# A change to a kernel

A Trainium2 kernel in raw Bass. Each change is traced through the code before it is run; then its result is given, and at the end why.

## The inputs

From the reference program:

~~~python
D_MODEL = 1024
BATCH = 1
SEQ = 1024
DEPTH = 1
M_HEADS = 4
M_V_DIM = 128
M_QK_DIM = 64
M_CHUNK = 64
A_HEADS = 8
A_HEAD_DIM = 64
WINDOWS = (128, 512, 2048)
DILATIONS = (1, 4, 16)
ROT_DIM = A_HEAD_DIM // 4
ROPE_THETA = 500000.0
MIX_WIDTH = M_HEADS * M_V_DIM + A_HEADS * A_HEAD_DIM
IN_SPLITS = (M_HEADS * M_QK_DIM, M_HEADS * M_QK_DIM, M_HEADS * M_V_DIM, M_HEADS * M_V_DIM,
             4 * M_HEADS, A_HEADS * A_HEAD_DIM, A_HEADS * A_HEAD_DIM, A_HEADS * A_HEAD_DIM)
IN_COLS = sum(IN_SPLITS)
D_FF = 2816
N_MOD = 9
HALF_STEP = 0.5
EPS = 1e-6
NEG_INF = -1e30
DEPTH_2 = 2
HEAD_DIM = 64
ATTN_W = D_MODEL // 2
N_Q_HEADS = ATTN_W // HEAD_DIM
N_KV_HEADS = N_Q_HEADS // 4
GQA_GROUP = N_Q_HEADS // N_KV_HEADS
KV_W = N_KV_HEADS * HEAD_DIM
CONV_W = D_MODEL // 4
CONV_HEADS = CONV_W // HEAD_DIM
CONV_K = 3
FFT_W = D_MODEL // 4
FFT_GROUP_DIM = 64
FFT_GROUPS = FFT_W // FFT_GROUP_DIM
MIX_W = ATTN_W + CONV_W + FFT_W
IN_W = sum(IN_SIZES)
GRID_W = 64
def setup_inputs(seed=0):
    out = dict(first_inputs(seed))
    for name, value in second_inputs(seed + 1).items():
        if name != "x":
            out[name + "_2"] = value
    return out
def setup_inputs(seed=0):
    import zlib
    import numpy as np
    out = dict(_drawn_inputs(seed))
    spreads = {}
    factors = {'g_ffn1': 8.0,
     'g_mix': 7.952,
     'g_q': 8.0,
     'g_k': 8.0,
     'g_mh': 51.436,
     'g_ffn2': 8.0,
     'g_final': 2.763,
     'b_ada_2': 8.0,
     'q_gain_2': 8.0,
     'k_gain_2': 8.0,
     'ln_b_2': 3.898}
    for name, (base, spread) in spreads.items():
        noise = np.random.default_rng([zlib.crc32(name.encode()), seed]).standard_normal(out[name].shape)
        drawn = base * np.exp(spread * noise) if base else spread * noise
        out[name] = __import__('jax').numpy.asarray(drawn.astype(out[name].dtype))
    for name, factor in factors.items():
        out[name] = (out[name] * factor).astype(out[name].dtype)
    return out
~~~

## The kernel

This version passes the check below. Parts that the changes do not touch are left out, as marked.

~~~python
from contextlib import ExitStack
import numpy as np
import concourse.bass as bass
from concourse import mybir
F32 = mybir.dt.float32
F32R = mybir.dt.float32r
ALU = mybir.AluOpType
ACT = mybir.ActivationFunctionType
AX = mybir.AxisListType
P = 128
S = 1024
D = 1024
# ... lines 13 to 28 left out
M_HEADS, M_QK, M_V = 4, 64, 128
A_HEADS, A_DIM = 8, 64
ROWS = 36
# ... lines 32 to 58 left out
    def mark(self, *event):
        self.count += self.step
        self.value[event] = self.count
        self.latest[self.owner] = (self.sem, self.count)
        return self.sem, self.step
    def at(self, *event):
        if self.dry:
            return self.sem, self.value.get(event, 1)
        return self.sem, self.value[event]
    def now(self):
        return self.sem, self.count
class Idle:
    def then_inc(self, sem, n):
        return self
    def wait_ge(self, sem, n):
        return self
# ... lines 75 to 82 left out
        self.full = psum[:, 2 * i:2 * i + 2, :].rearrange("p a b -> p (a b)")
        self.half = [psum[:, 2 * i + h, :] for h in range(2)]
class Pairs:
    def __init__(self, psum):
        self.pairs = [Pair(psum, i) for i in range(4)]
        self.of, self.place = {}, {}
# ... lines 89 to 91 left out
    def wait_for(self, e, banks):
        waits = []
        for b in banks:
            if self.until[b] is not None and self.until[b] not in waits:
                waits.append(self.until[b])
        for before, which in waits:
            e.wait_ge(*before.at(*which))
    def take(self, e, key, emptied, *event):
        self.turn += self.turn % 2
        while self.turn // 2 % 4 in self.kept:
            self.turn += 2
        i = self.turn // 2 % 4
        self.turn += 2
        self.wait_for(e, (2 * i, 2 * i + 1))
        return self.over(i, key, emptied, *event)
    def over(self, i, key, emptied, *event):
        self.until[2 * i] = self.until[2 * i + 1] = (emptied, event)
        self.of[key], self.place[key] = self.pairs[i], i
# ... lines 110 to 117 left out
        self.of[key] = self.pairs[b // 2].half[b % 2]
# ... lines 119 to 125 left out
        self.of[key] = self.pairs[b // 2].half[b % 2]
# ... lines 127 to 138 left out
        self.at, self.due = 0, []
# ... lines 140 to 146 left out
        for part in range(parts_of(tag)):
# ... lines 148 to 269 left out
def memory(nc, ctx):
    t = Box()
    def sb(name, shape, dt, scope):
        return scope.enter_context(nc.sbuf_tensor(name, shape, dt))
    def rings(name, n, shape, dt, scope):
        return [sb(f"{name}{i}", shape, dt, scope) for i in range(n)]
# ... lines 276 to 287 left out
    t.one = sb("one", [P, 1], F32, ctx)
# ... lines 289 to 296 left out
    def gap(name, size, scope):
        sb(f"{name}_gap", [P, size // 4], F32, scope)
# ... lines 299 to 303 left out
    for n in (1, 2):
        f = t.ffn[n] = Box()
        with ExitStack() as sc:
            back = halves(f"h{n}b", sc)
# ... lines 308 to 342 left out
    m = t.proj1 = Box()
    with ExitStack() as hs:
# ... lines 345 to 347 left out
        with ExitStack() as sc:
            m.li, m.lf, m.t1, m.b, m.M, m.nm = [sb(f"ml_row_{n}", [ROWS, S], F32, sc)
                                                for n in ("li", "lf", "t1", "b", "M", "nm")]
            m.mrow = sb("ml_m", [ROWS, 16], F32, sc)
            m.dec = sb("ml_dec", [ROWS, ST], F32, sc)
            m.dex = sb("ml_decx", [ROWS, ROWS, ST], F32, sc)
            m.QA = sb("ml_QA", [P, S], F32, sc)
            m.QB = sb("ml_QB", [P, S], F32, sc)
        with ExitStack() as sc:
            gap("a", 32 * 1024, sc)
            m.norm = Box()
            m.norm.kept = None
            m.norm.t = rings("nm_t", 4, [P, HALF], F32, sc)
            m.norm.r, m.norm.u = norm_tiles("nm", sc)
        gap("rope1", 50 * 1024, hs)
        m.st = [sb("p1b_o", [P, S], F32, hs), t.sq]
# ... lines 364 to 378 stand in the diff
        gap("ml_2", 512, sc)
        m.hs = rings("ml_hs", 2, [P, ST, M_V], F32, sc)
        m.dn = rings("ml_den", 2, [P, 12], F32, sc)
        m.ss = sb("ml_ss", [P, 3, ST], F32, sc)
        m.mo = rings("ml_mo", 2, [P, S], F32, sc)
        m.E.append([sb(f"ml_E1{d}", [P, ST, P], F32, sc) for d in range(2)])
        m.st = rings("ml_o", 2, [P, S], F32, sc)
        gap("ml_3", 4 * 1024 - 192, sc)
        m.colsA = sb("ml_colsA", [P, ST, P], F32, sc)
# ... lines 388 to 416 left out
        a.sums = sb(f"{name}_sums", [P, A_HEADS * ST], F32, scope)
# ... lines 418 to 435 left out
    for l in range(2):
# ... lines 437 to 469 left out
        with ExitStack() as ma:
            m.mixa = split(f"mix2a{l}", [P, 4, S], ma)
            def fourier_tiles(sc, m=m, l=l):
# ... lines 473 to 478 left out
                m.row = sb(f"fo{l}_row", [P, 2, P], F32, sc)
                gap(f"fo{l}", 35 * 1024, sc)
# ... lines 481 to 484 left out
            m.t = rings(f"mix2{l}_t", 4, [P, S], F32, ma)
            m.w = [split(f"out2{l}_w0", [P, BLK], ma)]
            m.mixb = split(f"mix2{l}b", [P, 4, S], ma)
            m.w.append(split(f"out2{l}_w1", [P, BLK], ma))
            m.lng, m.lnb, m.gain = rings(f"lno{l}_row", 3, [P, D], F32, ma)
    return t
def scratch(nc):
    d = Box()
    d.proj = nc.dram_tensor("proj_scratch", [24, P, S], F32).ap()
    d.qk_hi = nc.dram_tensor("qk_hi_scratch", [8, P, S], F32R).ap()
    d.qk_lo = nc.dram_tensor("qk_lo_scratch", [8, P, S], F32R).ap()
# ... lines 496 to 501 stand in the diff
    return d
def build(nc, ins, out):
    with ExitStack() as ctx:
        program_of(nc, ctx, ins, out)
def program_of(nc, ctx, ins, out):
    t, d = memory(nc, ctx), scratch(nc)
    ps = Pairs(t.psum)
    plan = make_plan(ins)
    latest, point, signals = {}, {}, []
    def signal(name, owner, step=1):
        signals.append(Signal(ctx.enter_context(nc.semaphore(name)), owner, step, latest))
        return signals[-1]
    def loaded(name, owner, n):
        return [signal(f"{name}{i}", owner, 16) for i in range(n)]
    def here(me, name):
        point[(me, name)] = latest.get(me, (signals[0].sem, 1))
    def passed(who, name):
        return point.get((who, name), (signals[0].sem, 1))
    tile_done, ada_turned, sum_done = (signal(n, "PE") for n in ("tile_done", "ada_turned", "sum_done"))
    rope_sum, rope_turn, v_turned = (signal(n, "PE") for n in ("rope_sum", "rope_turn", "v_turned"))
# ... lines 522 to 528 stand in the diff
    half_res, mix_hi, copied = (signal(n, "ACT") for n in ("half_res", "mix_hi", "copied"))
    ml_act, conv_act, four_act = (signal(n, "ACT") for n in ("ml_act", "conv_act", "four_act"))
    ln_squares, ln_z, ln_h, ln_hi, x_tok = (signal(n, "ACT") for n in ("ln_squares", "ln_z", "ln_h", "ln_hi", "x_tok"))
    ready, w_done, mod = (signal(n, "DVE") for n in ("ready", "w_done", "mod"))
    norm, scaled, h_lo, gated, a_lo = (signal(n, "DVE") for n in ("norm", "scaled", "h_lo", "gated", "a_lo"))
    x_new, summed, rope_dve, out_lo = (signal(n, "DVE") for n in ("x_new", "summed", "rope_dve", "out_lo"))
    maxed, num_lo, recip, res_done = (signal(n, "DVE") for n in ("maxed", "num_lo", "recip", "res_done"))
    last_scaled, added, t_sums = (signal(n, "DVE") for n in ("last_scaled", "added", "t_sums"))
    mix_lo, ml_dve, conv_dve, four_dve = (signal(n, "DVE") for n in ("mix_lo", "ml_dve", "conv_dve", "four_dve"))
    ln_cols, ln_x, ln_dve, ln_lo, w_gained = (signal(n, "DVE") for n in ("ln_cols", "ln_x", "ln_dve", "ln_lo", "w_gained"))
    og_scaled, og_gated, summed_g = (signal(n, "Pool") for n in ("og_scaled", "og_gated", "summed_g"))
    w_low, heads_lo = (signal(n, "Pool") for n in ("w_low", "heads_lo"))
    halves_in = loaded("halves_joined", "POOL", 2)
    const_in, x_in = signal("const_in", "SP", 16), loaded("x_in", "SP", 2)
# ... lines 543 to 548 stand in the diff
    row_in, gain_stored = signal("row_in", "POOL", 16), signal("gain_stored", "POOL", 16)
    table_in, gates_in, rows_stored = (signal(n, "POOL", 16) for n in ("table_in", "gates_in", "rows_stored"))
    hi_stored, lo_stored = loaded("hi_stored", "POOL", 2), loaded("lo_stored", "POOL", 2)
    st_stored = loaded("st_stored", "POOL", 4)
    q_in, k_in, v_in = loaded("q_in", "POOL", 2), loaded("k_in", "POOL", 2), loaded("v_in", "POOL", 2)
    inv_out, inv_in = loaded("inverse_out", "SP", 2), loaded("inverse_in", "SP", 2)
    q_later, k_later, v_later = loaded("q_later_in", "SP", 2), loaded("k_later_in", "SP", 2), loaded("v_later_in", "SP", 2)
    at_const, at_gate, mo_in = signal("at_const_in", "SP", 16), signal("at_gate_in", "SP", 16), loaded("mo_in", "POOL", 2)
    mix_in, fo_const, fo_stored = loaded("mix_in", "POOL", 4), signal("fo_const_in", "POOL", 16), signal("fo_stored", "POOL", 16)
# ... lines 558 to 570 left out
    def ml_drained(e):
        for h in (1, 2):
            e.wait_ge(*st_stored[h % 2].at("ml", h))
# ... lines 574 to 581 left out
        for part in range(parts_of(tag) if kind == "w" else 0):
# ... lines 583 to 601 left out
    t.mix1.at.mask = t.raw[first_out1 % RAW][:, 0:1920]
# ... lines 603 to 653 left out
    def tensor_program(e):
# ... lines 655 to 728 left out
        def seven_products(n, i):
# ... lines 730 to 745 left out
            def sums(j):
# ... lines 747 to 752 left out
            product(b22, w_sum(0), sums(0), True).then_inc(*tile_done.mark("fifth", n, i))
            e.wait_ge(*copied.at("first", n, i))
            product(b21, w_sum(1), sums(1), False).then_inc(*tile_done.mark("second", n, i))
            product(b11, lambda k: (NS + k) * 256, tokens(0, NS), True)
            e.wait_ge(*added.at("second", n, i))
            product(b21, w_sum(2), sums(2), False).then_inc(*tile_done.mark("third", n, i))
            product(b12, w_sum(3), tokens(1, NS), True)
            e.wait_ge(*copied.at("third", n, i))
            product(b21, lambda k: (NS + k) * 256 + P, sums(3), False).then_inc(*tile_done.mark("block", n_, 0))
# ... lines 762 to 879 left out
        def rows_turn(m):
            for _ in range(6):
                yield
            for n, src in enumerate((m.QA, m.QB)):
                p = ps.take(e, ("rows", n), staged, "rows", n)
                e.wait_ge(*ml_dve.at("rows ready"))
                e.wait_ge(*ml_act.at("rows ready"))
                for c in range(ST):
                    mm = e.transpose(p.full[:, c * P:(c + 1) * P], src[:, c * P:(c + 1) * P], ident)
                mm.then_inc(*ml_pe.mark("rows", n))
                yield
        def proj1():
# ... lines 892 to 935 left out
        def ml_keys(pr):
            m = t.ml
            p = ps.take(e, ("ml k", pr), ml_act, "k", pr)
            e.wait_ge(*ml_qk[2 + pr].at(2 + pr))
            for c in range(ST):
                mm = e.transpose(p.full[:, c * P:(c + 1) * P], m.qk[2 + pr][:, c * P:(c + 1) * P], ident)
            mm.then_inc(*ml_pe.mark("k", pr))
        def ml_early():
# ... lines 944 to 949 left out
            mm.then_inc(*ml_pe.mark("dec"))
        def ml_prepare(h):
            m = t.ml
            i, pr, lo = h % 2, h // 2, 64 * (h % 2)
            part = slice(lo, lo + 64)
            qt, kt = m.qk[pr], m.qk[2 + pr]
# ... lines 956 to 961 left out
            for j0 in (0, 4):
                for dr in range(2):
                    p = ps.take(e, ("ml kv", h, j0, dr), ml_dve, "C", h, j0, dr)
                    e.wait_ge(*ml_act.at("kw", h, dr))
# ... lines 966 to 968 left out
                    for j in range(j0, min(j0 + 4, ST - 1)):
                        c = j if dr == 0 else ST - 1 - j
                        mm = e.matmul(p.full[part, (j % 4) * 256:(j % 4) * 256 + M_V + 1], m.kw[dr][:, c, :],
                                      m.v1[c // 4][:, c % 4, h, :], start=True, stop=True)
                    mm.then_inc(*ml_pe.mark("kv", h, j0, dr))
                    yield
            p = ps.take(e, ("ml s", h), ml_dve, "S", h, 1)
            e.wait_ge(*ml_qk[pr].at(pr))
            for c in range(ST):
                mm = e.matmul(p.full[:, c * P:(c + 1) * P], kt[part, c * P:(c + 1) * P], qt[part, c * P:(c + 1) * P],
                              start=True, stop=True)
            mm.then_inc(*ml_pe.mark("s", h))
            yield
        def ml_outputs(h):
# ... lines 983 to 1004 stand in the diff
            yield
            yield
            p = ps.take(e, ("ml o", h), ml_dve, "out", h)
            ps.keep(("ml o", h))
            e.wait_ge(*ml_dve.at("normed", h))
            for c in range(ST):
                mm = e.transpose(p.full[:, c * P:(c + 1) * P], m.hs[h % 2][:, c, :], ident)
            mm.then_inc(*ml_pe.mark("o", h))
            yield
            ps.give(("ml o", h))
            yield
        def attention(name, mix, kv_of, a, masked, early=()):
            n = A_HEADS * ST
            free = (lambda u: maxed.at(name, "raw", u)) if masked else (lambda u: exped.at(name, u))
            p_s = [ps.take(e, (name, "s", i), maxed if masked else exped, name, *(("raw",) if masked else ()), n - 2 + i)
# ... lines 1020 to 1255 left out
    def scalar_program(e):
# ... lines 1257 to 1265 left out
        def round_weights(n, part):
            if low_by_pool(n):
                return
            if plan[n][0] == "w":
# ... lines 1270 to 1277 left out
                e.wait_ge(*w_sums.at(n))
# ... lines 1279 to 1294 left out
        def square_half(stage, dd, h, acc, place):
            e.wait_ge(*x_new.at(stage, "half", dd, h))
            if dd == 0:
                dst = acc[:, h * HALF:(h + 1) * HALF]
            else:
# ... lines 1300 to 1302 left out
                dst = sqh[j % 2]
            e.activation(dst, t.x[:, dd, h * HALF:(h + 1) * HALF], ACT.Square).then_inc(*squared.mark(stage, dd, h))
# ... lines 1305 to 1311 left out
        def ffn(n):
            f, stage = t.ffn[n], f"ffn{n}"
            ish, stat = (0, "ffn1") if n == 1 else (6, "after mix")
            if n == 1:
                e.wait_ge(*ready.at("eps"))
# ... lines 1317 to 1428 left out
        def rows_work(m, st):
            yield
            e.wait_ge(*ml_dve.at("turned f"))
            e.activation(m.t1[:], m.lf[:], ACT.Abs).then_inc(*ml_act.mark("abs"))
            e.wait_ge(*ml_act.now())
            e.activation(m.t1[:], m.t1[:], ACT.Exp, scale=-1.0).then_inc(*ml_act.mark("exp"))
            e.wait_ge(*ml_act.now())
            e.activation(m.t1[:], m.t1[:], ACT.Ln, bias=t.one[0:ROWS, 0:1]).then_inc(*ml_act.mark("softplus"))
# ... lines 1437 to 1440 left out
            e.wait_ge(*ml_dve.at("row decays"))
            e.activation(m.dec[:], m.dec[:], ACT.Exp).then_inc(*ml_act.mark("dec"))
            for r0, r1, rv in ((0, 32, 1), (32, 36, -1)):
                s_, o_ = slice(r0, r1), slice(64 + r0, 64 + r1)
                for dst, src, rows in ((m.QA, m.t1, o_), (m.QB, m.lf, o_), (m.QB, m.b, s_)):
                    e.activation(dst[rows, ::rv], src[s_, :], ACT.Exp).then_inc(*ml_act.mark("rows ready"))
            yield
            for n in range(2):
                e.wait_ge(*ml_pe.at("rows", n))
# ... lines 1450 to 1452 left out
        def proj1():
# ... lines 1454 to 1501 left out
        def ml_keys(pr):
            e.wait_ge(*ml_pe.at("k", pr))
            e.activation(t.ml.ktok[:, :, pr * P:(pr + 1) * P], ps.of[("ml k", pr)].full.rearrange("p (c k) -> p c k", c=ST),
                         ACT.Identity).then_inc(*ml_act.mark("k", pr))
        def ml_decay(h, dr):
            m, row, E = t.ml, 32 * dr + h, t.ml.E[h % 2][dr]
            e.wait_ge(*ml_masked.at(h, dr))
            if h >= 2:
                e.wait_ge(*ml_pe.at("l", h - 2, dr, 4))
            for c in range(ST):
                e.activation(E[:, c, :], (m.nb[dr] if h else E)[:, c, :], ACT.Exp,
                             bias=m.colsA[:, c, row:row + 1]).then_inc(*ml_act.mark("E", h, dr))
        def ml_weighted(h):
            m = t.ml
            for dr in range(2):
                row = 32 * dr + h
                e.wait_ge(*(ml_pe.at("kv", h - 1, 4, dr) if h else ml_act.now()))
                for c in range(ST):
                    e.activation(m.kw[dr][:, c, :], m.ktok[:, c, h * 64:(h + 1) * 64], ACT.Identity,
                                 scale=m.colsB[:, c, 64 + row:64 + row + 1]).then_inc(*ml_act.mark("kw", h, dr))
        def ml_prepare(h):
            if h % 2 == 0:
                if h:
                    ml_keys(h // 2)
                    e.wait_ge(*ml_act.now())
# ... lines 1527 to 1529 left out
            for dr in range(2):
                if h:
                    ml_decay(h, dr)
                yield
            for _ in range(5):
                yield
        def ml_outputs(h):
# ... lines 1537 to 1545 stand in the diff
            m, i = t.ml, h % 2
# ... lines 1547 to 1553 stand in the diff
                             ACT.Square).then_inc(*ml_act.mark("square", h, f))
            e.wait_ge(*ml_dve.at("mean", h))
            e.activation(m.ss[:, 1, :], m.ss[:, 0, :], ACT.Abs_reciprocal_sqrt,
                         bias=t.eps[:, 0:1]).then_inc(*ml_act.mark("guess", h))
            yield
            yield
            yield
# ... lines 1561 to 1565 left out
        def attention(name, mix, m, tag, masked):
# ... lines 1567 to 1589 left out
            def numerators(u):
# ... lines 1591 to 1594 left out
                e.activation(s[:], s[:] if masked else ps.of[(name, "s", u % 2)].full, ACT.Exp, bias=m[:],
                             scale=-1.0 if masked else 1.0, accum_out=a.sums[:, u:u + 1]).then_inc(*exped.mark(name, u))
# ... lines 1597 to 1641 left out
        def high_tokens(l, j):
# ... lines 1643 to 1645 left out
            for part, dst in enumerate((m.ha, m.hb)):
                src = m.hf[:, part * HALF:(part + 1) * HALF].rearrange("p (k q) -> p k q", k=4)
                e.activation(dst[0][:, :, j * P:(j + 1) * P], src, ACT.Identity).then_inc(*ln_hi.mark(l, j))
# ... lines 1649 to 1800 left out
    def vector_program(e):
# ... lines 1802 to 1835 left out
        def end_chunk(layer, i):
            chunk_before[0] = (layer, i)
            dst = mod_cols(layer, i)
# ... lines 1839 to 1843 left out
            e.tensor_tensor(dst, dst, bias, ALU.add).then_inc(*mod.mark(layer, i))
# ... lines 1845 to 1862 left out
        def modulated(stage, stat, m, h_, gain, ish, isc, h):
# ... lines 1864 to 1869 left out
            ready = norm.now()
            yield
            e.wait_ge(*ready)
            for k in range(KT + 2):
                if k < KT:
                    dst, before = tile_of(m, k, h)
# ... lines 1876 to 2051 left out
        def rows_work(m):
            e.memset(m.QA[:], 0.0).then_inc(*ml_dve.mark("zero A"))
# ... lines 2054 to 2059 left out
            e.wait_ge(*ml_act.at("softplus"))
# ... lines 2061 to 2081 left out
            e.tensor_tensor(T1, mp, M3, ALU.subtract).then_inc(*ml_dve.mark("inter"))
# ... lines 2083 to 2086 left out
            e.tensor_tensor(m.dec[:].unsqueeze(2), m.mrow[:, 0:ST].unsqueeze(2), M3[:, :, P - 1:P],
                            ALU.subtract).then_inc(*ml_dve.mark("row decays"))
            yield
            for r0, r1, rv in ((0, 32, 1), (32, 36, -1)):
                s_ = slice(r0, r1)
                e.tensor_copy(m.QA[s_, ::rv], m.li[s_, :]).then_inc(*ml_dve.mark("rows ready"))
                e.tensor_scalar(m.nm[s_, ::rv], m.M[s_, :], -1.0, None, ALU.mult).then_inc(*ml_dve.mark("minus M"))
            e.wait_ge(*ml_act.at("dec"))
            e.tensor_tensor(m.dex[:], ident[0:ROWS, 0:ROWS].unsqueeze(2).to_broadcast([ROWS, ROWS, ST]),
                            m.dec[:].unsqueeze(1).to_broadcast([ROWS, ROWS, ST]), ALU.mult).then_inc(*ml_dve.mark("decays"))
# ... lines 2097 to 2099 left out
        def proj1():
# ... lines 2101 to 2135 left out
            e.memset(t.ml.C[:, :, 0, :], 0.0).then_inc(*ml_dve.mark("zero C"))
        def ml_early():
            m, p = t.ml, ps.of[("ml dec",)]
            e.wait_ge(*ml_pe.at("dec"))
            for hh in range(M_HEADS):
                for dr in range(2):
                    row, hp = 32 * dr + hh, slice(64 * (hh % 2), 64 * (hh % 2) + 64)
                    e.tensor_copy(m.decB[hp, hh // 2, dr, :], p.full[hp, row * ST:(row + 1) * ST]).then_inc(*ml_dve.mark("dec"))
            for g in range(2):
                e.memset(m.v1[g][:, :, :, M_V:M_V + 1], 1.0).then_inc(*ml_dve.mark("ones"))
        def ml_prepare(h):
            m = t.ml
            i, pr, lo = h % 2, h // 2, 64 * (h % 2)
# ... lines 2149 to 2153 left out
            for j0 in (0, 4):
                for dr in range(2):
                    p = ps.of[("ml kv", h, j0, dr)]
                    e.wait_ge(*ml_pe.at("kv", h, j0, dr))
                    if h >= 2 and j0 == 0:
                        e.wait_ge(*ml_pe.at("i", h - 2, 1, 4))
                    for j in range(j0, min(j0 + 4, ST - 1)):
                        e.wait_ge(*(ml_dve.now() if j != j0 else
                                    ml_dve.at("C", h, 0, dr) if j0 else ml_dve.at("zero C")))
                        e.scalar_tensor_tensor(out=m.C[part, dr, j + 1, :], in0=m.C[part, dr, j, :],
                                               scalar=m.decB[part, pr, dr, j:j + 1],
                                               in1=p.full[part, (j % 4) * 256:(j % 4) * 256 + M_V + 1],
                                               op0=ALU.mult, op1=ALU.add).then_inc(*ml_dve.mark("C", h, j0, dr))
                    yield
            e.wait_ge(*ml_pe.at("s", h))
            for dr in range(2):
                e.wait_ge(*ml_act.at("E", h, dr))
                e.tensor_tensor(m.E[i][dr][:], m.E[i][dr][:], ps.of[("ml s", h)].full.rearrange("p (c t) -> p c t", c=ST),
                                ALU.mult).then_inc(*ml_dve.mark("S", h, dr))
            yield
        def ml_outputs(h):
            m, n = t.ml, 0
            i = h % 2
# ... lines 2177 to 2197 stand in the diff
                        if h == 0 and c0 == 0:
# ... lines 2199 to 2209 stand in the diff
            for f in range(2):
                e.wait_ge(*ml_act.at("square", h, f))
                e.tensor_reduce(m.ss[:, 0, 4 * f:4 * f + 4], sqh[f].rearrange("p (c v) -> p c v", c=4), AX.X,
                                ALU.add).then_inc(*ml_dve.mark("ss", h, f))
            e.wait_ge(*ml_dve.now())
            e.tensor_scalar(m.ss[:, 0, :], m.ss[:, 0, :], 1.0 / M_V, None, ALU.mult).then_inc(*ml_dve.mark("mean", h))
            yield
            r, u, var = m.ss[:, 1, :], m.ss[:, 2, :], m.ss[:, 0, :]
            e.wait_ge(*ml_act.at("guess", h))
# ... lines 2219 to 2224 left out
            e.tensor_tensor(m.hs[i][:], m.hs[i][:], r.unsqueeze(2).to_broadcast([P, ST, M_V]), ALU.mult).then_inc(*ml_dve.mark("normed", h))
            yield
            yield
            e.wait_ge(*ml_pe.at("o", h))
            e.wait_ge(*mo_in[i].at(h))
            if h == 2:
                e.wait_ge(*st_stored[0].at("ml", 0))
            if h == 3:
                e.wait_ge(*st_stored[1].at("ml", 1))
# ... lines 2234 to 2241 left out
        def attention(name, mix, m, tag, masked, early=None):
            n, a, mixa, gated_ = A_HEADS * ST, m.at, m.mixa, not masked
            def maximum(u):
                p, s, least, i = ps.of[(name, "s", u % 2)], a.nu[u % len(a.nu)], a.sm[u % len(a.sm)], u % ST
                e.wait_ge(*scored.at(name, u))
                if masked:
                    if u == 0:
                        e.wait_ge(*at_const.at(name))
                    if u >= len(a.nu):
                        e.wait_ge(*num_turned.at(name, u - len(a.nu), 1))
# ... lines 2252 to 2263 left out
            def inverse_sums(z):
                e.wait_ge(*exped.at(name, 4 * z + 3))
                e.reciprocal(a.inv[:, 4 * z:4 * z + 4], a.sums[:, 4 * z:4 * z + 4]).then_inc(*recip.mark(name, z))
# ... lines 2267 to 2286 left out
                e.scalar_tensor_tensor(out=part, in0=ps.of[(name, "rows")].half[z % 2][64:128, :], scalar=1024.0, in1=part,
                                       op0=ALU.mult, op1=ALU.mult).then_inc(*last_scaled.mark(*event))
# ... lines 2289 to 2344 left out
        def low_tokens(l, j):
            m = t.b2[l]
            e.wait_ge(*ln_hi.at(l, j))
            for part, dst in enumerate((m.ha, m.hb)):
                c = slice(j * P, (j + 1) * P)
                src = m.hf[:, part * HALF:(part + 1) * HALF].rearrange("p (k q) -> p k q", k=4)
                e.tensor_tensor(dst[1][:, :, c], src, dst[0][:, :, c].bitcast(F32), ALU.subtract).then_inc(*ln_lo.mark(l, j))
# ... lines 2352 to 2394 left out
        def gate_weights(l):
            row = t.b2[l].gain[:, HALF:D]
            for i in (2, 3):
# ... lines 2398 to 2401 left out
                e.tensor_tensor(w, w, row.unsqueeze(1).to_broadcast([P, 4, HALF]), ALU.mult).then_inc(*w_gained.mark(n))
# ... lines 2403 to 2459 left out
        def block2(l):
# ... lines 2461 to 2478 left out
            back = slice(S - 1, HALF, -1)
# ... lines 2480 to 2485 left out
            def fold():
                for g in range(2):
# ... lines 2488 to 2490 left out
                    e.tensor_tensor(m.even[:, g, 1:HALF], m.fu[:, g, 1:HALF], m.fu[:, g, back], ALU.add).then_inc(
                        *four_dve.mark("even", l, g))
                    e.tensor_tensor(m.odd[:, g, 1:HALF], m.fu[:, g, 1:HALF], m.fu[:, g, back], ALU.subtract).then_inc(
# ... lines 2494 to 2553 left out
            def gated_results():
                for g in range(2):
                    e.wait_ge(*four_dve.at("back", l, g))
                    e.tensor_tensor(m.fu[:, g, 0:HALF], m.even[:, g, :], m.gf[:, g, 0:HALF], ALU.mult).then_inc(
                        *four_dve.mark("out forth", l, g))
                    e.tensor_tensor(m.fu[:, g, back], m.odd[:, g, 1:HALF], m.gf[:, g, back], ALU.mult).then_inc(
# ... lines 2560 to 2568 left out
        e.memset(t.one[:], 1.0).then_inc(*ready.mark("one"))
        e.memset(t.eps[:, 0:1], EPS).then_inc(*ready.mark("eps rms"))
        e.memset(t.eps[:, 1:2], LN_EPS).then_inc(*ready.mark("eps norm"))
        e.memset(t.eps[:, 2:3], EPS * LN_EPS).then_inc(*ready.mark("eps"))
# ... lines 2573 to 2609 left out
    def gpsimd_program(e):
# ... lines 2611 to 2642 left out
        def proj1():
# ... lines 2644 to 2659 left out
            for kind, b, half in P1B_ORDER:
                out, done = m.st[j % 2], st_stored[j % 2]
                if kind == "gates":
# ... lines 2663 to 2667 left out
                    e.dma_start(m.t1[32:36, :], gate[32:36, :]).then_inc(*gates_in.mark("i back"))
                    e.dma_start(m.lf[0:32, :], gate[64:96, :]).then_inc(*gates_in.mark("f forth"))
                    e.dma_start(m.b[32:36, :], gate[96:100, :]).then_inc(*gates_in.mark("f back"))
# ... lines 2671 to 2687 left out
            fence("mlstm")
            for i in range(j - 2, j):
                e.wait_ge(*st_stored[i % 2].at("p1b", i))
        def causal(h):
            m = t.ml
            for dr in range(2):
                if h == 0 and dr == 0:
# ... lines 2695 to 2709 stand in the diff
                    first_heads("attn1", t.mix1.at)
                e.wait_ge(*ml_dve.at("out", h))
                e.dma_start(d.mix[h], m.st[h % 2][:]).then_inc(*st_stored[h % 2].mark("ml", h))
                if h + 2 < M_HEADS:
                    e.dma_start(m.mo[h % 2][:], d.proj[14 + h]).then_inc(*mo_in[h % 2].mark(h + 2))
        def load_q(name, a, hd):
            i, r = hd % 2, slice(64 * (hd % 2), 64 * (hd % 2) + 64)
            e.dma_start(a.q[i][0:64, :], d.qk_hi[hd // 2][r, :]).then_inc(*q_in[i].mark(name, hd))
            e.dma_start(a.q[i][64:128, :], d.qk_lo[hd // 2][r, :]).then_inc(*q_in[i].mark(name, hd))
        def load_kv(name, a, kv):
            i, r, tile = kv % 2, slice(64 * (kv % 2), 64 * (kv % 2) + 64), 4 + kv // 2
# ... lines 2721 to 2784 left out
        def row(dst, src, *event):
            e.dma_start(dst[:], src.unsqueeze(0).to_broadcast([P, D])).then_inc(*row_in.mark(*event))
        def block2(l):
# ... lines 2788 to 2817 left out
            for j in range(10):
                if j < 8:
                    e.wait_ge(*staged.at(("in2", l, 6 + j)))
                    dst = d.proj[6 + j]
                else:
                    e.wait_ge(*conv_dve.at("out", l, j - 8))
                    dst = d.mix[4 + j - 8]
                e.dma_start(dst, m.st[j % 4][:]).then_inc(*st_stored[j % 4].mark(f"p2b{l}", j))
# ... lines 2826 to 2852 left out
        def ffn(n):
            last = None
            for i in range(2, FF_TILES):
# ... lines 2856 to 2866 left out
                e.tensor_tensor(s1, w21, w22, ALU.add).then_inc(*w_sums.mark(b, 1))
                e.tensor_tensor(s3, w11, w21, ALU.subtract).then_inc(*w_sums.mark(b, 3))
                e.wait_ge(*w_sums.at(b, 1))
                e.tensor_tensor(s2, s1, w11, ALU.subtract).then_inc(*w_sums.mark(b, 2))
                e.wait_ge(*w_sums.now())
                e.tensor_tensor(s4, w12, s2, ALU.subtract).then_inc(*w_sums.mark(b))
# ... lines 2873 to 2883 left out
        row(t.acc, ins["rows"][0], "final")
        block2(0)
        block2(1)
    def sync_program(e):
        issued = [0]
        def weights(upto):
            while issued[0] < min(upto, len(plan)):
                n = issued[0]
                _, src, shape, _ = plan[n]
                dst, (sem, inc) = raw_of(n), (early_in[n] if n < EARLY else w_in[n % RAW]).mark(n)
                if len(shape) == 2:
                    dst = dst.rearrange("p (a b) -> p a b", a=shape[0])
                if n >= EARLY + RAW:
                    e.wait_ge(*split_done(n - RAW))
                e.dma_start(dst, src).then_inc(sem, inc)
                issued[0] += 1
        def first_block(tag):
            return next(n for n, entry in enumerate(plan) if entry[3] == tag)
        def p1b_stored(kind, b, half=0):
            tiles_ = [entry for entry in P1B_ORDER if entry[0] in ("tile", "cols")]
            j = tiles_.index((kind, b, half))
            e.wait_ge(*st_stored[j % 2].at("p1b", j))
        def mlstm():
            m = t.ml
# ... lines 2908 to 2920 stand in the diff
                e.dma_start(m.v1[g][:].rearrange("p c h v -> p (c h) v")[:, :, 0:M_V],
# ... lines 2922 to 2929 stand in the diff
            e.dma_start(t.mix1.at.mask[:], ins["band"]).then_inc(*at_const.mark("attn1"))
            for h in (2, 3):
# ... lines 2932 to 2937 stand in the diff
            i, r = hd % 2, slice(64 * (hd % 2), 64 * (hd % 2) + 64)
            e.wait_ge(*scored.at(name, (hd - 1) * ST - 1))
            e.dma_start(a.q[i][0:64, :].bitcast(F32), d.qk_hi[hd // 2][r, :].bitcast(F32)).then_inc(*q_later[i].mark(name, hd))
            e.dma_start(a.q[i][64:128, :].bitcast(F32), d.qk_lo[hd // 2][r, :].bitcast(F32)).then_inc(*q_later[i].mark(name, hd))
        def later_k(name, a, kv):
            i, r, tile = kv % 2, slice(64 * (kv % 2), 64 * (kv % 2) + 64), 4 + kv // 2
            e.wait_ge(*scored.at(name, (kv - 1) * ST - 1))
# ... lines 2945 to 3025 left out
def shape_constants():
# ... lines 3027 to 3059 left out
    row = np.repeat(np.arange(S // 64, dtype=f), 64)[:, None] * inv2
# ... lines 3061 to 3151 left out
~~~

## The check

Each version is built for the chip and then run in the instruction-level simulator with its race detector on. The run must end, and the outputs must be finite and agree with the reference within bounds. A version can fail by a data race, a semaphore race, a deadlock, NaN or inf, wrong values, a read of memory that it has not written, or a refusal by the build. The simulator fills memory that was never written with NaN and refuses most reads of bytes that still belong to an earlier tile.

## Change 1, to the kernel above

~~~diff
--- before.py
+++ after.py
@@ -364,15 +364,16 @@
         m.h = list(zip(front, halves("hmb", hs)))
     m = t.ml = Box()
     with ExitStack() as sc:
-        m.qk = [sb(f"ml_{n}", [P, S], F32, sc) for n in ("q0", "q1")] + [None, sb("ml_k1", [P, S], F32, sc)]
+        m.qk = [sb(f"ml_{n}", [P, S], F32, sc) for n in ("q0", "q1")] + [None, None]
         m.C = sb("ml_C", [P, 2, ST, M_V + 1], F32, sc)
         m.nb = rings("ml_minus_M", 2, [P, ST, P], F32, sc)
-        gap("ml_0", 32 * 1024 - 28 * 1024 - 64, sc)
+        m.qw = [sb("ml_qw0", [P, S], F32, sc)]
+        m.qk[3] = sb("ml_k1", [P, S], F32, sc)
         m.ktok = sb("ml_ktok", [P, ST, 256], F32, sc)
         m.kw = rings("ml_kw", 2, [P, ST, M_QK], F32, sc)
         m.v1 = rings("ml_v", 2, [P, 4, M_HEADS, M_V + 1], F32, sc)
-        m.num = rings("ml_num", 2, [P, 4, M_V + 1], F32, sc)
-        gap("ml_1", 65 * 1024 + 512 - 60 * 1024 - 128 - 4 * 1024 - 32, sc)
+        m.qw.append(sb("ml_qw1", [P, S], F32, sc))
+        gap("ml_1", 65 * 1024 + 512 - 60 * 1024 - 4 * 1024 - 192, sc)
         m.E = [[sb(f"ml_E0{d}", [P, ST, P], F32, sc) for d in range(2)]]
         m.qk[2] = sb("ml_k0", [P, S], F32, sc)
         m.colsB = sb("ml_colsB", [P, ST, P], F32, sc)
@@ -496,6 +497,7 @@
     d.v = nc.dram_tensor("v_split_scratch", [2, P, ST * 4, P], F32R).ap()
     d.mv = nc.dram_tensor("mv_rows", [P, ST, 512], F32).ap()
     d.ml_nm = nc.dram_tensor("ml_minus_M", [ROWS, S], F32).ap()
+    d.ml_w = nc.dram_tensor("ml_inter", [ROWS, S], F32).ap()
     d.inv = nc.dram_tensor("inverse_sums", [3, A_HEADS * ST, P], F32).ap()
     d.mix = nc.dram_tensor("mix_scratch", [KT, P, S], F32).ap()
     d.gain = nc.dram_tensor("gain_rows", [2, D], F32).ap()
@@ -522,7 +524,7 @@
     scored, num_turned, pv_done = (signal(n, "PE") for n in ("scored", "num_turned", "pv_done"))
     ml_pe, four_pe, sums_row = signal("ml_pe", "PE"), signal("four_pe", "PE"), signal("sums_row", "PE")
     x_turned, z_turned = signal("x_turned", "PE"), signal("z_turned", "PE")
-    ml_masked, w_sums = (signal(n, "Pool") for n in ("ml_masked", "w_sums"))
+    ml_masked, w_sums, ml_scaled = (signal(n, "Pool") for n in ("ml_masked", "w_sums", "ml_scaled"))
     cs_done, w_hi, squared, guessed = (signal(n, "ACT") for n in ("cs_done", "w_hi", "squared", "guessed"))
     h_hi, gate_silu, a_hi, rope_act = (signal(n, "ACT") for n in ("h_hi", "gate_silu", "a_hi", "rope_act"))
     out_hi, staged, exped, num_hi = (signal(n, "ACT") for n in ("out_hi", "staged", "exped", "num_hi"))
@@ -543,6 +545,7 @@
     w_in, early_in = loaded("w_in", "SP", RAW), loaded("w_early_in", "SP", EARLY)
     ml_const, minus_M_in = signal("ml_const_in", "SP", 16), loaded("ml_minus_M_in", "SP", 4)
     ml_qk, ml_v = loaded("ml_qk_in", "SP", 4), loaded("ml_v_in", "SP", 2)
+    w_stored, ml_w_in = signal("ml_inter_stored", "SP", 16), loaded("ml_inter_in", "SP", 4)
     ml_stored3 = signal("ml_last_stored", "SP", 16)
     u_in, g_in, alt_in = loaded("fo_u_in", "POOL", 2), signal("fo_g_in", "POOL", 16), signal("fo_alternating_in", "POOL", 16)
     out_stored = signal("out_stored", "SP", 16)
@@ -983,22 +986,19 @@
             m = t.ml
             i, pr, lo = h % 2, h // 2, 64 * (h % 2)
             part = slice(lo, lo + 64)
-            qt = m.qk[pr]
             for dr in range(2):
                 for c0 in (0, 4):
-                    pl = ps.take(e, ("ml l", h, dr, c0), ml_dve, "num", h, dr, c0)
+                    p = ps.take(e, ("ml l", h, dr, c0), ml_dve, "h", h, dr, c0)
                     e.wait_ge(*ml_dve.at("S", h, dr))
-                    for c in range(c0, c0 + 4):
-                        mm = e.matmul(pl.full[:, (c % 4) * 256:(c % 4) * 256 + M_V + 1], m.E[i][dr][:, c, :],
-                                      m.v1[c // 4][:, c % 4, h, :], start=True, stop=True)
-                    mm.then_inc(*ml_pe.mark("l", h, dr, c0))
-                    pi = ps.take(e, ("ml i", h, dr, c0), ml_dve, "inter", h, dr, c0)
                     e.wait_ge(*ml_dve.at("C", h, 4, dr))
+                    e.wait_ge(*ml_scaled.at(h, dr))
                     for c in range(c0, c0 + 4):
                         j = c if dr == 0 else ST - 1 - c
-                        mm = e.matmul(pi.full[:, (c % 4) * 256:(c % 4) * 256 + M_V + 1], qt[part, c * P:(c + 1) * P],
-                                      m.C[part, dr, j, :], start=True, stop=True)
-                    mm.then_inc(*ml_pe.mark("i", h, dr, c0))
+                        to = p.full[:, (c % 4) * 256:(c % 4) * 256 + M_V + 1]
+                        local = e.matmul(to, m.E[i][dr][:, c, :], m.v1[c // 4][:, c % 4, h, :], start=True, stop=False)
+                        inter = e.matmul(to, m.qw[dr][part, c * P:(c + 1) * P], m.C[part, dr, j, :], start=False, stop=True)
+                    local.then_inc(*ml_pe.mark("l", h, dr, c0))
+                    inter.then_inc(*ml_pe.mark("i", h, dr, c0))
                     yield
         def ml_norm(h):
             m = t.ml
@@ -1537,9 +1537,13 @@
             m, n = t.ml, 0
             for dr in range(2):
                 for c0 in (0, 4):
-                    nu, de = m.num[n % 2], m.dn[n % 2]
-                    e.wait_ge(*ml_dve.at("num", h, dr, c0))
-                    e.activation(de[:, 0:4].unsqueeze(2), nu[:, :, M_V:M_V + 1], ACT.Abs).then_inc(*ml_act.mark("abs", h, dr, c0))
+                    sums = ps.of[("ml l", h, dr, c0)].full.rearrange("p (c v) -> p c v", c=4)[:, :, M_V:M_V + 1]
+                    e.wait_ge(*ml_pe.at("i", h, dr, c0))
+                    if dr:
+                        e.wait_ge(*ml_dve.at("h", h, 0, c0))
+                    elif h:
+                        e.wait_ge(*ml_dve.at("h", h - 1, 1, c0))
+                    e.activation(m.dn[n % 2][:, 0:4].unsqueeze(2), sums, ACT.Abs).then_inc(*ml_act.mark("abs", h, dr, c0))
                     n += 1
                     yield
         def ml_norm(h):
@@ -1547,7 +1551,7 @@
             if h == 0:
                 e.wait_ge(*st_stored[1].at("p1b", 11))
             for f in range(2):
-                e.wait_ge(*ml_dve.at("h", h))
+                e.wait_ge(*ml_dve.at("h", h, 1, 4))
                 if h:
                     e.wait_ge(*ml_dve.at("ss", h - 1, f))
                 e.activation(sqh[f].rearrange("p (c v) -> p c v", c=4), m.hs[i][:, 4 * f:4 * f + 4, :],
@@ -2177,21 +2181,14 @@
             for dr in range(2):
                 row = 32 * dr + h
                 for c0 in (0, 4):
-                    pi3, pl3 = (ps.of[(w, h, dr, c0)].full.rearrange("p (c v) -> p c v", c=4)[:, :, 0:M_V + 1]
-                                for w in ("ml i", "ml l"))
-                    nu, de = m.num[n % 2], m.dn[n % 2]
-                    e.wait_ge(*ml_pe.at("i", h, dr, c0))
-                    e.tensor_tensor(nu[:], pi3, m.colsA[:, c0:c0 + 4, 64 + row:64 + row + 1].to_broadcast([P, 4, M_V + 1]),
-                                    ALU.mult).then_inc(*ml_dve.mark("inter", h, dr, c0))
-                    e.wait_ge(*ml_dve.now())
-                    e.tensor_tensor(nu[:], nu[:], pl3, ALU.add).then_inc(*ml_dve.mark("num", h, dr, c0))
+                    p3 = ps.of[("ml l", h, dr, c0)].full.rearrange("p (c v) -> p c v", c=4)
+                    de = m.dn[n % 2]
                     yield
                     e.wait_ge(*ml_act.at("abs", h, dr, c0))
                     e.tensor_tensor(de[:, 4:8].unsqueeze(2), de[:, 0:4].unsqueeze(2), m.colsB[:, c0:c0 + 4, row:row + 1],
                                     ALU.max).then_inc(*ml_dve.mark("den", h, dr, c0))
                     e.wait_ge(*ml_dve.now())
                     e.reciprocal(de[:, 8:12], de[:, 4:8]).then_inc(*ml_dve.mark("1/den", h, dr, c0))
-                    rb = de[:, 8:12].unsqueeze(2).to_broadcast([P, 4, M_V])
                     dst = m.hs[i][:, c0:c0 + 4, :]
                     e.wait_ge(*ml_dve.now())
                     if dr == 0:
@@ -2199,11 +2196,13 @@
                             e.wait_ge(*st_stored[0].at("p1b", 12))
                         if h >= 2:
                             e.wait_ge(*ml_pe.at("o", h - 2))
-                        e.tensor_tensor(dst, nu[:, :, 0:M_V], rb, ALU.mult).then_inc(*ml_dve.mark("h", h))
+                        e.tensor_tensor(dst, p3[:, :, 0:M_V], de[:, 8:12].unsqueeze(2).to_broadcast([P, 4, M_V]),
+                                        ALU.mult).then_inc(*ml_dve.mark("h", h, dr, c0))
                     else:
-                        e.tensor_tensor(nu[:, :, 0:M_V], nu[:, :, 0:M_V], rb, ALU.mult).then_inc(*ml_dve.mark("back", h))
-                        e.wait_ge(*ml_dve.now())
-                        e.tensor_tensor(dst, dst, nu[:, :, 0:M_V], ALU.add).then_inc(*ml_dve.mark("h", h))
+                        for c in range(4):
+                            e.scalar_tensor_tensor(out=dst[:, c, :], in0=p3[:, c, 0:M_V], scalar=de[:, 8 + c:9 + c],
+                                                   in1=dst[:, c, :], op0=ALU.mult, op1=ALU.add).then_inc(
+                                *ml_dve.mark("h", h, dr, c0))
                     n += 1
         def ml_norm(h):
             m, i = t.ml, h % 2
@@ -2695,15 +2694,28 @@
                     e.wait_ge(*ml_const.at("tabs"))
                 E, table = (m.nb if h else m.E[0])[dr], m.mats[:, (1 + dr) * P:(2 + dr) * P]
                 e.wait_ge(*minus_M_in[2 + dr if h else dr].at(h))
+                if h:
+                    e.wait_ge(*ml_scaled.now())
                 e.tensor_tensor(E[:], E[:], table.unsqueeze(1).to_broadcast([P, ST, P]), ALU.add).then_inc(*ml_masked.mark(h, dr))
+        def weigh_queries(h):
+            m, part = t.ml, slice(64 * (h % 2), 64 * (h % 2) + 64)
+            e.wait_ge(*ml_qk[h // 2].at(h // 2))
+            e.wait_ge(*ml_masked.now())
+            for dr in range(2):
+                e.wait_ge(*ml_w_in[2 * (h % 2) + dr].at(h))
+                e.tensor_tensor(m.qw[dr][part, :], m.qw[dr][part, :], m.qk[h // 2][part, :], ALU.mult).then_inc(
+                    *ml_scaled.mark(h, dr))
         def mlstm():
             m = t.ml
             for h in range(2):
                 e.dma_start(m.mo[h][:], d.proj[12 + h]).then_inc(*mo_in[h].mark(h))
+            weigh_queries(0)
             causal(1)
+            weigh_queries(1)
             for h in range(M_HEADS - 1):
                 if h + 2 < M_HEADS:
                     causal(h + 2)
+                    weigh_queries(h + 2)
                 else:
                     e.wait_ge(*ml_pe.at("kv", M_HEADS - 1, 4, 1))
                     e.wait_ge(*ml_pe.at("l", M_HEADS - 2, 1, 4))
@@ -2908,13 +2920,23 @@
             def minus_M(dst, h, dr, i):
                 e.dma_start(dst[:].rearrange("p a b -> p (a b)"),
                             d.ml_nm[32 * dr + h].unsqueeze(0).to_broadcast([P, S])).then_inc(*minus_M_in[i].mark(h))
+            def inter_rows(h):
+                part = slice(64 * (h % 2), 64 * (h % 2) + 64)
+                for dr in range(2):
+                    if h >= 2:
+                        e.wait_ge(*ml_pe.at("i", h - 2, dr, 4))
+                    e.dma_start(m.qw[dr][part, :], d.ml_w[32 * dr + h].unsqueeze(0).to_broadcast([64, S])).then_inc(
+                        *ml_w_in[2 * (h % 2) + dr].mark(h))
             e.wait_ge(*rows_stored.at("minus M"))
             for dr in range(2):
                 minus_M(m.E[0][dr], 0, dr, dr)
             for j, n in enumerate(("ones", "causal", "anti")):
                 e.dma_start(m.mats[:, j * P:(j + 1) * P], ins["mats"][MAT[n]]).then_inc(*ml_const.mark("tabs"))
+            e.wait_ge(*ml_act.at("rows ready"))
+            e.dma_start(d.ml_w[:, :], t.proj1.QA[64:64 + ROWS, :]).then_inc(*w_stored.mark())
             p1b_stored("tile", 9, 0)
             e.dma_start(m.qk[2][:], d.proj[10]).then_inc(*ml_qk[2].mark(2))
+            e.wait_ge(*w_stored.at())
             e.wait_ge(*ml_pe.at("rows", 1))
             e.wait_ge(*ml_pe.at("dec"))
             for g in range(2):
@@ -2922,8 +2944,10 @@
                             d.mv[:, 4 * g:4 * g + 4, :].rearrange("p c (h v) -> p (c h) v", h=M_HEADS)).then_inc(*ml_v[g].mark(g))
             e.wait_ge(*passed("PE", "mlstm"))
             e.dma_start(m.qk[0][:], d.proj[8]).then_inc(*ml_qk[0].mark(0))
+            inter_rows(0)
             for dr in range(2):
                 minus_M(m.nb[dr], 1, dr, 2 + dr)
+            inter_rows(1)
             for i in (1, 3):
                 e.dma_start(m.qk[i][:], d.proj[8 + i]).then_inc(*ml_qk[i].mark(i))
             e.wait_ge(*w_done.at(first_out1))
@@ -2932,6 +2956,7 @@
                 for dr in range(2):
                     e.wait_ge(*ml_act.at("E", h - 1, dr))
                     minus_M(m.nb[dr], h, dr, 2 + dr)
+                inter_rows(h)
             e.wait_ge(*ml_dve.at("out", M_HEADS - 1))
             e.dma_start(d.mix[M_HEADS - 1], m.st[1][:]).then_inc(*ml_stored3.mark())
         def later_q(name, a, hd):
~~~

### Trace

1. The hunks in order.
 - `memory`: `m.qw[0]` replaces gap `ml_0`, k1 moves behind it, `m.qw[1]` replaces `m.num`, and gap `ml_1` is resized.
 - `scratch`: DRAM `d.ml_w` [36,1024].
 - Signals: `ml_scaled` (Pool), `w_stored`, `ml_w_in[4]` (SP).
 - PE `ml_outputs`: local and inter products accumulate into one pair, released by `"h",h,dr,c0`.
 - ACT: `abs` reads PSUM column 128 of each chunk; the square waits for `"h",h,1,4`.
 - DVE: `num` and `inter` are gone; `h` reads PSUM.
 - Pool: `weigh_queries`, plus a wait in `causal`.
 - SP: store of `QA[64:100]` to `d.ml_w`, a `w_stored` wait, and `inter_rows`.

2. Bytes per partition from the start of the ml scope.
 - New: q0 0, q1 4096, C 8192-16448, nb to 24640, qw0 to 28736, k1 to 32832, ktok to 41024, kw to 45120, v1 (2 x 8256) to 61632, qw1 to 65728, gap 1344 to 67072.
 - Old: ktok at 32768, v1 45056-61568, then num and a gap of 1376.
 - E0 starts at 67072 and no total grows.

3. What lies under these tiles in `proj1`? Lines 345 to 347 are left out. `m.h` pairs `front` with another `halves`, and eight K tiles of 512 fp32, hi and lo, make 32 KiB. That fits the 32 KiB step in the old gap, and it fits E0 being written before the row transposes finish.
 - With li at 32768: lf 36864, t1 40960, b 45056, M 49152, nm 53248, mrow 57344, dec 57408, dex 57440-58592, QA 58592-62688, QB 62688-66784. QB ends below 67072, as E0's early load requires.
 - So v1[1], 53376-61632, covers part of QA, and qw1 covers the rest of QA and part of QB.

4. PSUM accumulation. For c=0 and c=1 the regions are columns 0-128 and 256-384 of one bank. The order is local c0 (`start=True`), inter c0 (`start=False`), local c1 (`start=True`), inter c1. The second start clears the bank's bits, as the Trainium skill's PSUM page states, but chunk 0 has already received both products. Chunks 2 and 3 use the next bank alike. The last local product marks `l`, then the last inter product marks `i`, in issue order. The operands agree: E is [128,128] with v1 [128,129], and qw[part] is [64,128] with C[part] [64,129]. The values hold.

5. Is the weight the same as before? `colsA[..., 64+row]` came from transposing QA row 64+row, `exp(t1)`. `d.ml_w[32*dr+h]` is QA row 64+32*dr+h, already in token order through `::rv`. Multiplying q column by column is the same algebra.

6. Denominators: `abs` waits for `i`, and DVE waits for `abs` before reading the pair, so ACT and DVE do not meet in a bank. Ring `dn[n%2]`: n=2 (dr=1, c0=0) waits for `h(h,0,0)`, the user n=0; the next head's n=0 waits for `h(h-1,1,0)`. For dr=1 the four `scalar_tensor_tensor` have in0 in PSUM and in1 and scalar in SBUF, with only one tensor from PSUM. The `dst` they read was written two steps earlier, behind `ml_dve.now()`. PE takes a pair again only after `h`, which follows `abs`. Closed.

7. Deadlock in Pool and SP. Pool runs weigh(0), causal(1), weigh(1), causal(2), weigh(2), then waits for out(0). SP's `inter_rows(2)` waits for `i(0,dr,4)`, whose own products wait for scaled(0), S(0) and C(0). `inter_rows(3)` waits for `i(1,dr,4)`, which needs scaled(1), already past. On PE a pair waits for an `h` of an earlier step, which needs `abs` of that same earlier step. No cycle appears in the printed lines.

8. Semaphores: `ml_w_in[0]` rises to 32 for h=2 only after `i(0,0,4)`, which follows `ml_scaled(0,0)`, which follows Pool's wait for 16. The same holds for slots 1 to 3.

9. qw writes: `inter_rows(0)` follows SP's waits for `w_stored`, `rows 1`, `dec` and PE's fence, so qw1 over QA and QB is clear of both their readers. The v1 value DMAs also follow the `w_stored` wait.

10. The new store is a new reader of QA: `e.dma_start(d.ml_w[:, :], t.proj1.QA[64:64 + ROWS, :])`, ordered after ACT's `rows ready`. Who overwrites QA afterwards, other than SP? DVE's `ml_early` does: `e.memset(m.v1[g][:, :, :, M_V:M_V + 1], 1.0)`, on all 128 partitions. In v1[1] the ones sit at 53376 + 512 + 516k, k = 0..15. For k=10 that is 59048 and for k=15 it is 61628, both inside QA 58592-62688. Partitions 64 to 99 of those words are what the store reads.

11. Is that memset ordered after the store? Its body is printed whole: `e.wait_ge(*ml_pe.at("dec"))`, the decB copies, then the memset. `w_stored` is waited on only by SP. After that wait SP goes straight to `ml_pe.at("rows", 1)` and `ml_pe.at("dec")`, so SP issues nothing between it and `dec` that could carry the order to PE or DVE. Before it, SP issues k0, which follows the store in issue order only; a PE wait on `ml_qk[2]` does not prove that the store has finished, since the DMA page says DMAs of one queue are not ordered by completion. The PE lines before `dec` that are left out cannot supply an order, as nothing later than the `w_stored` wait has been issued. The old kernel had only PE readers of QA, which `dec` covered.

12. Remaining: ktok and kw slide 64 bytes, into t1 and b. ACT reads both there before its own later writes, and DVE's reads precede `rows ready`. `first_heads` is issued before S(3) is awaited while k1 now ends at 32832; the attention addresses are left out, so nothing is claimed.

13. Weighing: arithmetic, PSUM bits, operands and waits between heads hold. The fault is the DMA read of QA rows 64-99 against DVE's ones in v1[1], which no semaphore orders on any schedule. It rests on the 32 KiB reading of `front`, which the gap constants and the `w_stored` wait before the v1 loads support. The forecast is a data race in SBUF.

Verdict before the run: it fails with a data race (chance of passing: 24 in 100).

### Result

The version passed the check. It also gave the right result on a Trainium2 chip.

## Why change 1 passed

A near version failed with a data race:

~~~text
RaceCondition: Serialization hazard (Pool instruction with Q7 core 4 reading SBUF partitions 64-79 then Pool instruction with Q7 core 0 reading SBUF partitions 64-79): the earlier instruction is Pool instruction #154 and engine Pool is only synchronized with Pool instructions through #146 when the current instruction issues; two Q7 cores both reading, or both writing, the same 16 SBUF partitions at the same time can corrupt data and hang the Pool engine (seen on trn2 hardware). Make the Pool engine wait for the earlier instruction's completion before it issues the current one.
Earlier instruction:
[cut]
~~~

From that version to this one:

~~~diff
--- before.py
+++ after.py
@@ -365,8 +365,9 @@
     m = t.ml = Box()
     with ExitStack() as sc:
-        m.qk = [sb(f"ml_{n}", [P, S], F32, sc) for n in ("q0", "q1")] + [None, sb("ml_k1", [P, S], F32, sc)]
+        m.qk = [sb(f"ml_{n}", [P, S], F32, sc) for n in ("q0", "q1")] + [None, None]
         m.C = sb("ml_C", [P, 2, ST, M_V + 1], F32, sc)
         m.nb = rings("ml_minus_M", 2, [P, ST, P], F32, sc)
         m.qw = [sb("ml_qw0", [P, S], F32, sc)]
+        m.qk[3] = sb("ml_k1", [P, S], F32, sc)
         m.ktok = sb("ml_ktok", [P, ST, 256], F32, sc)
         m.kw = rings("ml_kw", 2, [P, ST, M_QK], F32, sc)
@@ -2694,8 +2695,11 @@
                 E, table = (m.nb if h else m.E[0])[dr], m.mats[:, (1 + dr) * P:(2 + dr) * P]
                 e.wait_ge(*minus_M_in[2 + dr if h else dr].at(h))
+                if h:
+                    e.wait_ge(*ml_scaled.now())
                 e.tensor_tensor(E[:], E[:], table.unsqueeze(1).to_broadcast([P, ST, P]), ALU.add).then_inc(*ml_masked.mark(h, dr))
         def weigh_queries(h):
             m, part = t.ml, slice(64 * (h % 2), 64 * (h % 2) + 64)
             e.wait_ge(*ml_qk[h // 2].at(h // 2))
+            e.wait_ge(*ml_masked.now())
             for dr in range(2):
                 e.wait_ge(*ml_w_in[2 * (h % 2) + dr].at(h))
~~~

The risky place is the Pool queue, where full-height and half-height operations alternate. `causal` works on all 128 partitions, so Q7 core 4 serves partitions 64-79. For odd h, `weigh_queries` takes `slice(64, 128)`. The cores are counted from the operand's start partition, so core 0 then serves 64-79.

The message states the deciding rule: two cores must not both read, or both write, the same 16 partitions at once. The Trainium skill's GPSIMD page adds that consecutive Pool instructions are no barrier between cores.

In `weigh_queries`, `e.wait_ge(*ml_masked.now())` makes Pool wait for the preceding `causal`. In `causal`, `e.wait_ge(*ml_scaled.now())` covers the reverse turn, core 0 followed by core 4, as from `weigh_queries(1)` to `causal(2)`.

The near version lacks both waits. Its message reports core 4 and then core 0 reading partitions 64-79, with Pool synchronized only through #146 when #154 matters. The pair is likely `causal(1)` followed by the first multiply of `weigh_queries(1)`; the message does not name it in the part shown. For even h the half starts at partition 0, and both operations use the same core for each 16 partitions. The version without only one of the two waits was not run.

The trace in hindsight. Step 7 listed the Pool order, "weigh(0), causal(1), weigh(1), causal(2)", but tested it only for deadlock. The start partition of `part` was never set beside `causal`'s full height, so the purpose of the two `now()` waits was missed.

Step 11 went wrong in setting aside `ml_qk[2]`. The store only reads QA, so what matters is that its reads have ended. The Trainium skill's DMA page says that within one queue of one SDMA engine a later descriptor's completion guarantees that earlier ones have finished reading. By that page's rule the store's 36 rows take 12 engines and the k0 load's 128 take 16, both the lowest-numbered. The load's completion can therefore close the read. Whether that wait precedes `dec` is not printed, so step 13's "on any schedule" claimed too much. The byte overlap also rests on an inferred base. The passing version has these same lines; the pass does not show which of the two closes them.

To carry over. When a change puts a Pool operation starting at partition 64 beside one starting at 0, map the cores from each operand's start and look for a wait in both directions. When a new DMA only reads a buffer that is reused, ask what proves its reads finished, not its writes.
